# A change to a kernel

A Trainium2 kernel in raw Bass. Each change is traced through the code before it is run; then its result is given, and at the end why.

## The inputs

From the reference program:

~~~python
D_MODEL = 1024
BATCH = 1
SEQ = 256
DEPTH = 2
N_MIXERS = 2
CONV_WIDTH = 3
ATTN_GROUPS = ((128, 1), (512, 4), (2048, 16))
N_GROUPS = len(ATTN_GROUPS)
HEADS_PER_GROUP = 5
HEAD_DIM = 64
ATTN_WIDTH = N_GROUPS * HEADS_PER_GROUP * HEAD_DIM
ROPE_THETA = 10000.0
D_FF = 2816
N_EXPERTS = 8
TOP_K = 2
D_FF_EXPERT = 2816
RMS_EPS = 1e-6
N_EVEN = (DEPTH + 1) // 2
N_ODD = DEPTH // 2
CTX_LEN = 256
GRID_W = 64
N_EVEN_2 = (DEPTH + 1) // 2
N_ODD_2 = DEPTH // 2
EPS = 1e-6
ML_HEADS = 4
ML_DQK = 128
ML_DV = 128
ML_CHUNK = 64
ML_QK_W = ML_HEADS * ML_DQK
ML_W = ML_HEADS * ML_DV
ML_GATES = 4 * ML_HEADS
GLA_HEADS = 4
GLA_DK = 64
GLA_DV = 128
GLA_LR = 16
GLA_TAU = 16.0
GLA_CHUNK = 32
GLA_QK_W = GLA_HEADS * GLA_DK
GLA_W = GLA_HEADS * GLA_DV
MIX_W = ML_W + GLA_W
IN_SIZES = (ML_QK_W, ML_QK_W, ML_W, ML_W, ML_GATES, GLA_QK_W, GLA_QK_W, GLA_W, GLA_W, 2 * GLA_LR)
IN_WIDTH = sum(IN_SIZES)
RW_HEAD = 64
RW_HEADS = D_MODEL // RW_HEAD
RW_DECAY_LR = 64
RW_A_LR = 64
def setup_inputs(seed=0):
    out = dict(first_inputs(seed))
    for name, value in second_inputs(seed + 1).items():
        if name != "x":
            out[name + "_2"] = value
    return out
def setup_inputs(seed=0):
    import zlib
    import numpy as np
    out = dict(_drawn_inputs(seed))
    spreads = {}
    factors = {'ffn_conv_b_2': 6.811,
     'ev_conv_b_2': 33.261,
     'ev_gla_b_2': 4.989,
     'ev_head_g_2': 64.0,
     'rw_w1_2': 8.0,
     'rw_w2_2': 8.0,
     'rw_a0_2': 4.938,
     'rw_a1_2': 5.036,
     'rw_a2_2': 4.935}
    for name, (base, spread) in spreads.items():
        noise = np.random.default_rng([zlib.crc32(name.encode()), seed]).standard_normal(out[name].shape)
        drawn = base * np.exp(spread * noise) if base else spread * noise
        out[name] = jnp.asarray(drawn.astype(out[name].dtype))
    for name, factor in factors.items():
        out[name] = (out[name] * factor).astype(out[name].dtype)
    return out
~~~

## The kernel

This version passes the check below. Parts that the changes do not touch are left out, as marked.

~~~python
import numpy as np
import concourse.bass as bass
from concourse import mybir
F32 = mybir.dt.float32
I32 = mybir.dt.int32
U32 = mybir.dt.uint32
ALU = mybir.AluOpType
ACT = mybir.ActivationFunctionType
AX = mybir.AxisListType
P = 128
D = 1024
KD = D // P
S = 256
T = 2 * S
F = 2816
KF = F // P
# ... lines 17 to 19 left out
EPS = 1e-6
RING = 11
UT = 16
EXPERT_UNITS = (2 * KF * KD + KF * KD) // UT
LAT = slice(S, T)
CTX = slice(0, S)
GRID_W = 64
CH = 64
NB = T // P
# ... lines 29 to 34 left out
    at, out = 0, {}
# ... lines 36 to 46 left out
WIDE = 512
class Signal:
    def __init__(self, nc, name):
        self.sem = nc.alloc_semaphore(name)
        self.base = 0
    def at(self, n):
        return self.base + n
class Share:
    def __init__(self, sem, base):
        self.sem, self.base = sem, base
    def at(self, n):
        return self.base + n
class Link:
    def __init__(self, signal, eng):
        self.s, self.eng, self.n, self.turn, self.per = signal, eng, 0, None, 0
# ... lines 62 to 70 left out
    def mark(self, ins):
        ins.then_inc(self.s.sem, 1)
        self.n += 1
    def wait(self):
        self.eng.wait_ge(self.s.sem, self.value())
# ... lines 76 to 79 left out
    def close(self):
        self.s.base += self.n
class Kernel:
    def __init__(self, nc, aps):
# ... lines 84 to 86 left out
        self.X = sb("X", [P, KD, T])
        self.H = sb("H", [P, KD, T])
        self.W = sb("W", [P, 16384])
# ... lines 90 to 94 left out
        self.sm = sb("sm", [P, 512])
        self.ps = nc.alloc_psum_tensor("ps", [P, 8, 512], F32)
        c = lambda i, n=1: self.const[:, i * P:(i + n) * P]
        self.ident, self.ones, self.prot = c(0), c(1), c(2)
# ... lines 99 to 101 left out
        self.spread = sb("spread", [P, 744])
        self.hat = sb("hat", [P, 4, P])
# ... lines 104 to 106 left out
        self.unit = 0
        sig = lambda n: Signal(nc, n)
        self.mm = sig("matmul_done")
# ... lines 110 to 115 left out
        self.dvel = sig("dve_order")
# ... lines 117 to 127 left out
    def shared(self, name, n):
        if name not in self.by_name:
            self.by_name[name] = Signal(self.nc, name)
        s = self.by_name[name]
        s.base += n
        return Share(s.sem, s.base - n)
    def v(self, name, i=0, n=1):
        s = VEC[name].start + i
        return self.vec[:, s:s + n]
    def slot(self, u):
# ... lines 138 to 145 stand in the diff
            order += [(1, v), (1, v + 1)]
# ... lines 147 to 156 stand in the diff
            if kind == 0 and 1 <= u < seven:
                self.product[u] = n
# ... lines 159 to 161 left out
            tiles = range(u * UT, min(u * UT + UT, len(owner))) if kind == 0 else ()
# ... lines 163 to 171 left out
        self.total = n
    def at(self, u):
        return self.place[0, u]
# ... lines 175 to 179 left out
def plan(owner):
# ... lines 181 to 193 left out
def gemm(k, pe, n_out, kt, rhs, out, before, signals, first=0, turn=None, rounds=0, plan=None, ada=None, ready=None,
         abreast=1, shared_bank=False, more=None):
    at_first = [o * kt + kk for kk in range(kt) for o in range(abreast)]
    for i in [first + t for t in at_first] + list(range(first + abreast * kt, first + n_out * kt)):
        o, kk = divmod(i - first, kt)
        u, p = divmod(i, UT)
        at = u if plan is None else plan.at(u)
# ... lines 201 to 209 left out
        mm = pe.matmul(out(o), lhsT=k.ring[:, k.slot(at), p * P:(p + 1) * P], rhs=rhs(kk),
                       start=kk == 0 and not (shared_bank and o % 2), stop=kk == kt - 1, skip_group_check=shared_bank)
# ... lines 212 to 216 left out
class Modulation:
    def __init__(self, k, groups, c, width, bank, done=None):
        self.k, self.groups, self.c, self.width, self.bank = k, groups, c, width, bank
        self.done = done or k.mm
        self.units = groups * KD // 4
        self.at = 7 if width == 1 else 22
        part = self.at + 32
        first = 0 if width == 1 else 312
        self.spread = k.spread[:, first:first + KD * part].rearrange("p (k n) -> p k n", k=KD)
# ... lines 226 to 239 left out
class Several:
    def __init__(self, *each):
        self.each = each
        self.units = sum(m.units for m in each)
        self.done = each[0].done if each else None
    def unit(self, pe, place, v):
        for m in self.each:
            if v < m.units:
                return m.unit(pe, place, v)
            v -= m.units
class Filling:
    def __init__(self, k, ada, place):
        self.k, self.ada, self.place, self.given = k, ada, place, 0
        self.done, self.base = ada.done, ada.done.base
        self.done.base += ada.units
# ... lines 255 to 258 left out
    def refill(self, sp, first=0, n=None):
# ... lines 260 to 264 left out
    def wait(self, eng, n=None):
        eng.wait_ge(self.done.sem, self.base + (self.ada.units if n is None else n))
# ... lines 267 to 273 left out
            def unit(u):
                sp.dma_start(k.ring[:, u, :], k.a["weights"][u]).then_inc(k.w_in[u], 16)
            sp.dma_start(k.vec[:, :], k.a["vectors"]).then_inc(vec_in.sem, 16)
            unit(0)
            sp.dma_start(k.X[:, :, LAT], k.a["tokens"][:, :, LAT]).then_inc(k.dma.sem, 16)
# ... lines 279 to 314 left out
    def __init__(self, k, ada, rows, tail):
        self.k, self.ada, self.rows, self.tail = k, ada, rows, tail
        self.copied, self.turned, self.taken = (k.shared("modulation_" + n, 1) for n in ("copied", "turned", "taken"))
        self.n = ada.width * ada.groups
    def scalar(self, act):
        act.activation(self.rows, self.k.ps[:, self.ada.bank, :], ACT.Copy).then_inc(self.copied.sem, 1)
# ... lines 321 to 329 left out
    def vector(self, dve):
        k = self.k
        link = Link(k.dvel, dve)
        dve.wait_ge(self.turned.sem, self.turned.at(1))
        self.tail(dve, link, k.ps[:, 5, 0:4 * self.n].rearrange("p (s o h) -> p o s h", s=4, h=self.ada.width))
        link.close()
        dve.sem_inc(self.taken.sem, 1)
# ... lines 337 to 347 left out
def finish1(k, ada, i, rows, late=None):
# ... lines 349 to 353 left out
        own = min(ada.groups, 6)
# ... lines 355 to 371 left out
def ada1(k, bank, groups=6, done=None):
    return Modulation(k, groups, 0, 1, bank, done)
def ada2(k, bank, done=None):
    return Modulation(k, 12, 8, 2, bank, done)
class Rms:
    COLUMNS, SPREAD = 4, 5
    def __init__(self, k, name, blocks, at, squares=KD):
        self.k, self.blocks = k, blocks
        self.squares = k.shared(f"{name}_squares", squares)
        self.sums, self.mean, self.root, self.inverse, self.spread = (
            k.shared(f"{name}_{n}", 1) for n in ("sums", "mean", "root", "inverse", "spread"))
        self.own = slice(min(blocks), max(blocks) + 1)
        self.r = k.sm[:, at:at + NB]
        self.first = True
    def add_up(self, pe, x, blocks):
        for n, b in enumerate(blocks):
            mm = pe.matmul(self.k.ps[:, self.COLUMNS, b:b + 1], lhsT=x[:, n * P:(n + 1) * P], rhs=self.k.ones[:, 0:1],
                           start=self.first, stop=True, skip_group_check=True)
            self.first = False
        return mm
    def invert(self, dve):
        own = self.own
        dve.wait_ge(self.sums.sem, self.sums.at(1))
        dve.tensor_scalar(self.r[:, own], self.k.ps[:, self.COLUMNS, own], 1.0 / D, EPS, ALU.mult, ALU.add).then_inc(self.mean.sem, 1)
        dve.wait_ge(self.root.sem, self.root.at(1))
        dve.reciprocal(self.r[:, own], self.r[:, own]).then_inc(self.inverse.sem, 1)
        dve.wait_ge(self.spread.sem, self.spread.at(1))
    def take_root(self, act):
        act.wait_ge(self.mean.sem, self.mean.at(1))
        act.activation(self.r[:, self.own], self.r[:, self.own], ACT.Sqrt).then_inc(self.root.sem, 1)
# ... lines 402 to 407 left out
class ContextSums:
    def __init__(self, k):
        self.k = k
        self.tiles = [k.W[:, 12288 + S * i:12288 + S * (i + 1)] for i in range(KD)]
        self.squares, self.added, self.sums = (k.shared(f"context_{n}", c) for n, c in (("squares", KD), ("added", KD - 1), ("sums", 1)))
        self.kept = k.sm[:, 420:422]
    def scalar(self, act):
        for i in range(KD):
            act.activation(self.tiles[i], self.k.X[:, i, CTX], ACT.Square).then_inc(self.squares.sem, 1)
    def pool(self, pool):
        for i in range(1, KD):
# ... lines 419 to 421 left out
            pool.tensor_tensor(self.tiles[0], self.tiles[0], self.tiles[i], ALU.add).then_inc(self.added.sem, 1)
    def tensor(self, pe):
        k = self.k
        pe.wait_ge(self.added.sem, self.added.at(KD - 1))
        for b in range(2):
            mm = pe.matmul(k.ps[:, 3, b:b + 1], lhsT=self.tiles[0][:, b * P:(b + 1) * P], rhs=k.ones[:, 0:1], start=True, stop=True)
        mm.then_inc(self.sums.sem, 1)
    def vector(self, dve):
        dve.wait_ge(self.sums.sem, self.sums.at(1))
        dve.tensor_copy(self.kept, self.k.ps[:, 3, 0:2])
class Beside(Rms):
    def __init__(self, k, cols, sq, total):
        super().__init__(k, "beside", range(cols.start // P, cols.stop // P), 400)
        self.added = k.shared("beside_added", KD - 2)
        n = cols.stop - cols.start
        self.sq, self.total = [x[:, 0:n] for x in sq], total[:, 0:n]
    def square(self, act, o, src):
        if o >= 2:
            act.wait_ge(self.added.sem, self.added.at(max(1, o - 2)))
        act.activation(self.sq[o % 2], src, ACT.Square).then_inc(self.squares.sem, 1)
    def add(self, pool):
        for o in range(1, KD - 1):
            pool.wait_ge(self.squares.sem, self.squares.at(o + 1))
            if o > 1:
                pool.wait_ge(self.added.sem, self.added.at(o - 1))
            pool.tensor_tensor(self.total, self.sq[0] if o == 1 else self.total, self.sq[o % 2], ALU.add)\
                .then_inc(self.added.sem, 1)
    def add_tiles(self, pe):
        pe.wait_ge(self.added.sem, self.added.at(KD - 2))
# ... lines 451 to 456 stand in the diff
        self.halves = [(h, c) for h, c in enumerate((CTX, LAT)) if c.start >= cols.start and c.stop <= cols.stop]
        self.normed, self.h = k.shared("normed", KD), k.shared("input_ready", KD)
    def tensor(self, pe):
        self.rms.add_tiles(pe)
        self.rms.to_all(pe)
    def vector(self, dve):
        k, cols = self.k, self.cols
        self.rms.invert(dve)
        for i in range(KD):
            dve.tensor_tensor(k.H[:, i, cols], k.X[:, i, cols], k.ps[:, Rms.SPREAD, cols], ALU.mult).then_inc(self.normed.sem, 1)
    def scalar(self, act):
        k = self.k
        self.rms.take_root(act)
        for i in range(KD):
            act.wait_ge(self.normed.sem, self.normed.at(i + 1))
            for h, c in self.halves:
                ins = act.activation(k.H[:, i, c], k.H[:, i, c], ACT.Identity, scale=self.scale(i, h), bias=self.shift(i, h))
            ins.then_inc(self.h.sem, 1)
# ... lines 475 to 518 stand in the diff
        self.g, self.pairs = g, pairs
        self.paired, self.first_spread, self.changed = k.shared("paired", 1), k.shared("first_spread", 1), k.shared("changed", KD)
        self.before = k.sm[:, 400:404]
        self.six, self.context, self.part = k.sm[:, 402:408], k.sm[:, 420:422], k.sm[:, 416:418]
        self.sums_of_x = k.sm[:, 408:412]
    def tensor(self, pe):
        k, rms = self.k, self.rms
        pe.wait_ge(self.paired.sem, self.paired.at(1))
        rms.add_up(pe, self.pairs[0], rms.blocks)
        pe.wait_ge(rms.squares.sem, rms.squares.at(2 * KD))
        rms.add_up(pe, self.pairs[KD - 1], rms.blocks).then_inc(rms.sums.sem, 1)
# ... lines 530 to 534 left out
    def vector(self, dve):
        k, rms, part = self.k, self.rms, self.part
        columns = k.ps[:, Rms.COLUMNS, :]
        link = Link(k.dvel, dve)
        dve.tensor_scalar(rms.r[:, 0:2], self.context, 1.0 / D, EPS, ALU.mult, ALU.add)
        total = self.pairs[0]
        for i in range(1, KD - 1):
            dve.wait_ge(rms.squares.sem, rms.squares.at(2 * i + 2))
# ... lines 543 to 553 left out
        spread = k.ps[:, Rms.SPREAD, :]
# ... lines 555 to 568 left out
        k, rms = self.k, self.rms
# ... lines 570 to 582 left out
def parts2(k, layer, which):
    m, v = k.mod2, 3 * which
    return lambda t, h: m[:, layer, (v + 1) * 8 + t, h:h + 1], lambda t, h: m[:, layer, v * 8 + t, h:h + 1]
class Gate:
    def __init__(self, k, layer, which, cols):
        self.k, self.layer, self.which, self.cols = k, layer, which, cols
        self.g = k.sm[:, 0:16].rearrange("p (t h) -> p t h", h=2)
        self.known = k.shared("gate_known", 1)
        self.halves = [(h, c) for h, c in enumerate((CTX, LAT)) if c.start >= cols.start and c.stop <= cols.stop]
    def vector(self, dve):
        v = 3 * self.which + 2
        dve.tensor_tensor(self.g, self.k.mod2[:, self.layer, v * 8:v * 8 + 8, :],
                          self.k.v("norm_g2", self.layer * 32 + (2 * self.which + 1) * 8, 8).unsqueeze(2).to_broadcast([P, 8, 2]),
                          ALU.mult).then_inc(self.known.sem, 1)
    def out(self, act, Y, o, src):
        act.wait_ge(self.known.sem, self.known.at(1))
        for h, c in self.halves:
            own = slice(c.start - self.cols.start, c.stop - self.cols.start)
# ... lines 601 to 630 left out
    n_out, h, units = 24, S // 2, 12
# ... lines 632 to 634 left out
    unit_done, out_done, signals, total = p.unit_done, p.out_done, p.signals, p.total
    done = {("C21", 0): 8, ("C12", 0): 8, ("first", 0): 2}
    for n, name in enumerate(("S1", "S3", "S2", "S4")):
        done[name, 1] = n + 1
    for n, name in enumerate(("T1", "T3", "T2", "T4")):
        done[name, 0] = n + 5
# ... lines 641 to 647 left out
    seven = Seven(k, p, k.H[:, :, LAT], S, (n_out + 8) * S, done)
    seven.top = lambda u: Z[:, CONV_ORDER[2 * u], h:S]
    seven.bottom = lambda u: Z[:, CONV_ORDER[2 * u + 1], :]
# ... lines 651 to 654 left out
            sp.dma_start(k.X[:, :, CTX], k.a["tokens"][:, :, CTX]).then_inc(k.dma.sem, 16)
# ... lines 656 to 664 left out
                pe.wait_ge(k.act.sem, k.act.at(done["first", u - 1]))
# ... lines 666 to 692 left out
                dve.wait_ge(k.act.sem, k.act.at(done["first", u]))
# ... lines 694 to 723 left out
def stage_out_residual(k, x, gate, rms, finishes, context=None):
    nc = k.nc
    unit_done, out_done, signals, total = plan([i // KD for i in range(8 * KD)])
# ... lines 727 to 767 left out
        self.k, self.plan, self.h, self.done = k, plan, n // 2, done
        h = self.h
        self.B = lambda a, b: B[:, 4 * a - 4:4 * a, h * b - h:h * b]
        free = [at]
# ... lines 772 to 774 left out
        self.T = [None] + [take(4 * h).rearrange("p (k t) -> p k t", k=4) for _ in range(4)]
        self.S = [take(4 * WIDE).rearrange("p (s n) -> p s n", s=4) for _ in range(2)]
        self.x1, self.u2, self.u3, self.c12 = ([take(h), take(h)] for _ in range(4))
        self.up = [take(n), take(n)]
# ... lines 779 to 788 left out
        k, S, T, B, done = self.k, self.S[u % 2], self.T, self.B, self.done
        A = self.quarter(u)
        place = self.plan.at(u)
# ... lines 792 to 796 left out
        after = lambda name, u: pe.wait_ge(k.dve.sem, k.dve.at(done[name, u]))
# ... lines 798 to 816 left out
        k, T, B, done = self.k, self.T, self.B, self.done
# ... lines 818 to 824 left out
        k, S, done = self.k, self.S[u % 2], self.done
        A = self.quarter(u)
        place = self.plan.at(u)
# ... lines 828 to 837 left out
        k, done, h = self.k, self.done, self.h
# ... lines 839 to 856 left out
    owner = [t // KD for t in range(2 * KF * KD)] + [2 * KF + t // KF for t in range(KD * KF)]
    p = Plan(owner, ada.units, seven=KF)
    unit_done, out_done, signals, total = p.unit_done, p.out_done, p.signals, p.total
# ... lines 860 to 862 left out
    done = {("A", 0): 9}
    for n, name in enumerate(("S1", "S3", "S2", "S4")):
        done[name, 1] = n + 1
    for n, name in enumerate(("T1", "T3", "T2", "T4")):
        done[name, 0] = n + 5
# ... lines 868 to 880 left out
    seven = Seven(k, p, k.H[:, :, LAT], S, 7680, done)
# ... lines 882 to 891 left out
                pe.wait_ge(k.act.sem, k.act.at(done["first", u - 1]))
# ... lines 893 to 939 left out
                    dve.wait_ge(k.act.sem, k.act.at(done["first", u]))
# ... lines 941 to 968 left out
def stage_attention(k, pre, ada):
    nc = k.nc
    W = k.W
# ... lines 972 to 981 left out
    owner = [t // KD for t in range(16 * KD)] + [16 + u for u in range(4) for _ in range(UT)]
# ... lines 983 to 1198 left out
class Moe:
    def __init__(self, k):
        W = k.W
# ... lines 1202 to 1347 left out
class Slot:
    def __init__(self, k, moe, turn, mm, act, dve, weights, landed):
# ... lines 1350 to 1352 left out
        W = k.W
# ... lines 1354 to 1659 left out
class SecondSlots:
    def __init__(self, k, moe, gate, unit0):
        self.k, self.moe, self.gate, self.unit0 = k, moe, gate, unit0
        self.uses = [len(range(s, EXPERT_UNITS, 4)) for s in range(4)]
        self.side = k.W[:, 8192:16384].rearrange("p (s n) -> p s n", s=4)
# ... lines 1665 to 1688 left out
    def scalar(self, act):
        self.turns(act, lambda t: self.slot(t).scalar(act))
    def vector(self, dve):
        self.turns(dve, lambda t: self.slot(t).vector(
            dve, dve.value_load(self.moe.over[0:1, bass.ds(t, 1)], min_val=0, max_val=2 * NE - 1), self.gate))
def stage_square(k, cols, Y, gate, rms):
    nc = k.nc
    n = cols.stop - cols.start
    unit_done, out_done, signals, total = plan([i // KD for i in range(8 * KD)])
    with nc.Block() as block:
# ... lines 1699 to 1702 left out
        def _(pe):
            def before(o):
# ... lines 1705 to 1713 stand in the diff
        @block.scalar
        def _(act):
            for o in range(8):
                act.wait_ge(k.mm.sem, k.mm.at(out_done[o]))
                rms.square(act, o, k.ps[:, o % 4, 0:n])
                gate.out(act, Y, o, k.ps[:, o % 4, 0:n]).then_inc(k.act.sem, 1)
# ... lines 1720 to 1733 stand in the diff
    rows = S // GRID_W
    gate = Gate(k, layer, 1, cols)
    def up(dve, f):
        dve.wait_ge(k.mm.sem, k.mm.at(out_done[2 * f + 1]))
        dve.wait_ge(k.act.sem, k.act.at(f + 1))
        dve.tensor_tensor(A[:, f, :], k.ps[:, (2 * f + 1) % 4, 0:n], conv[:, f % 2, 0:n],
                          ALU.mult).then_inc(k.dve.sem, 1)
    with nc.Block() as block:
# ... lines 1742 to 1745 left out
        def _(pe):
            pre.tensor(pe)
            def before(o):
                if o >= 4:
# ... lines 1750 to 1756 stand in the diff
                    pe.wait_ge(k.act.sem, k.act.at(KF + o - 3))
                if o == 7 and finish:
# ... lines 1759 to 1764 stand in the diff
            gate.vector(dve)
            link = Link(k.dvel, dve)
            for f in range(KF):
                y, x = conv[:, f % 2, 0:n], k.ps[:, (2 * f) % 4, 0:n]
                w = lambda a, b: k.v("fcw", layer * 9 * KF + (3 * a + b) * KF + f)
                dve.wait_ge(k.mm.sem, k.mm.at(out_done[2 * f]))
# ... lines 1771 to 1789 left out
                    else:
                        ins.then_inc(k.dve.sem, 1)
# ... lines 1792 to 1797 stand in the diff
        @block.gpsimd
        def _(pool):
# ... lines 1800 to 1802 left out
        def _(act):
# ... lines 1804 to 1807 left out
            for o in range(8):
                act.wait_ge(k.mm.sem, k.mm.at(out_done[down0 + o]))
# ... lines 1810 to 1812 left out
                gate.out(act, Y, o, k.ps[:, o % 4, 0:n]).then_inc(k.act.sem, 1)
                if o == 5 and finish:
                    act.wait_ge(k.mm.sem, k.mm.at(unit_done[p.place[1, ada.units - 1]]))
# ... lines 1816 to 1824 left out
class Even:
    def __init__(self, k):
        W = k.W
# ... lines 1828 to 1839 left out
        free = lambda i: W[:, 10240 + i * T:10240 + (i + 1) * T]
        self.rows, self.w2, self.I, self.F, self.e, self.B = (self.gate[:, i, :] for i in range(6))
        self.L = [[free(0), free(1)], [free(2), free(3)]]
def stage_even_project(k, ev, pre, slots):
    nc = k.nc
    n_out = 21
    owner = [i // KD for i in range(n_out * KD)]
    unit_done, out_done, signals, total = plan(owner)
# ... lines 1848 to 1857 left out
    with nc.Block() as block:
# ... lines 1859 to 1865 left out
        def _(pe):
# ... lines 1867 to 1873 left out
            def before(o):
# ... lines 1875 to 1914 left out
        def _(dve):
# ... lines 1916 to 1951 left out
            def decays(j):
                one = k.ones[:, 0:1]
                for z in range(2):
                    L, C = ev.L[j][z], ev.C[j][z]
# ... lines 1956 to 2059 left out
def stage_even_mix(k, ev, done):
# ... lines 2061 to 2087 left out
    with nc.Block() as block:
# ... lines 2089 to 2228 left out
        def _(act):
            def decay(n):
                j, l, z = steps[n]
                C, E, D = ev.C[j][z], mx.E[n % 2], mx.D[n % 2]
# ... lines 2233 to 2298 left out
            def scale(i):
                act.wait_ge(sem["rstd"], 1 if i < EARLY else 2)
                for t in range(NB):
                    y = ev.qk[:, order[i], block_at(t)]
                    ins = act.activation(y, y, ACT.Copy, scale=ev.rstd[:, 4 * i + t:4 * i + t + 1])
                ins.then_inc(sem["scaled_act"], 1)
# ... lines 2305 to 2359 left out
            def scale(i):
                pool.wait_ge(sem["rstd"], 1 if i < EARLY else 2)
                y = ev.qk[:, order[i], :].rearrange("p (b d) -> p b d", b=NB)
                pool.tensor_tensor(y, y, ev.rstd[:, 4 * i:4 * i + 4].unsqueeze(2).to_broadcast([P, NB, P]),
                                   ALU.mult).then_inc(sem["scaled_pool"], 1)
# ... lines 2365 to 2370 left out
        def _(dve):
# ... lines 2372 to 2423 left out
            def normalise(u):
                h, z = divmod(u, 2)
                dve.wait_ge(sem["av"], u + 1)
                both = ps[:, 2:4, 0:258].rearrange("p a (t c) -> p a t c", t=2)
# ... lines 2428 to 2448 left out
            def inverse(i):
# ... lines 2450 to 2488 left out
def halves_of(x):
    return [x[:, 0:T], x[:, T:2 * T]]
def block2_even(k, slots):
    both = slice(0, T)
    ev = Even(k)
    first = AfterFirst(k, *parts2(k, 0, 0), [k.W[:, T * i:T * (i + 1)] for i in range(KD)], lambda t: k.v("final_g", t))
    done = stage_even_project(k, ev, first, slots)
# ... lines 2496 to 2508 stand in the diff
    XX = k.W[:, 0:4096].rearrange("p (o t) -> p o t", o=KD)
    XB = [k.W[:, 4096 * (b + 1):4096 * (b + 2)].rearrange("p (o t) -> p o t", o=KD) for b in range(2)]
    out = k.W[:, 12288:14336].rearrange("p (o t) -> p o t", o=4)
    owner = [i // KD for i in range(27 * KD)]
    unit_done, out_done, signals, total = plan(owner)
# ... lines 2514 to 2519 stand in the diff
        def _(sp):
            refill(k, sp, unit_done, 14, ahead=14)
        @block.tensor
        def _(pe):
            pre.tensor(pe)
            for n in range(6):
                first_o = 0 if n == 0 else last[n - 1] + 1
# ... lines 2527 to 2540 stand in the diff
                if quarter % 2 == 0:
                    pieces = [(x[:, 1:S], h[:, 0:S - 1])]
# ... lines 2543 to 2547 left out
                dve.wait_ge(turned.sem, turned.at(i + 1))
                for n, (a, b) in enumerate(pieces):
                    dve.tensor_tensor(a, a, b, ALU.add).then_inc(shifted.sem, 1)
            def mixed(n, i):
# ... lines 2552 to 2566 stand in the diff
                for i in range(KD):
                    mixed(n, i)
        @block.gpsimd
        def _(pool):
# ... lines 2571 to 2583 stand in the diff
                act.wait_ge(k.mm.sem, k.mm.at(out_done[o]))
                act.activation(k.X[:, 2 * (o - 24):2 * (o - 24) + 2, CTX],
                               k.ps[:, o % 4, :].rearrange("p (a t) -> p a t", a=2), f).then_inc(k.act.sem, 1)
            act.wait_ge(k.mm.sem, k.mm.at(out_done[26]))
            act.activation(k.X[:, 5, CTX], k.ps[:, 2, LAT], ACT.Sigmoid).then_inc(k.act.sem, 1)
# ... lines 2589 to 2594 left out
class Scan:
    TILES = 8
    SA, U, Y = (3, 4), (5, 6), 7
    def __init__(self, k):
# ... lines 2599 to 2607 left out
        blocks = lambda x: x.rearrange("p (n t) -> p n t", t=CH)
# ... lines 2609 to 2654 left out
def stage_rwkv(k):
# ... lines 2656 to 2658 left out
    E = float(np.exp(-0.5))
# ... lines 2660 to 2702 left out
            def place(z, i):
                c = sc.chunk(z, i)
                return c, c // 2, half(c % 2)
# ... lines 2706 to 3148 left out
def block2_rwkv(k, pre):
    stage_rwkv_project(k, pre)
# ... lines 3151 to 3161 stand in the diff
    first, second, third, fourth = ada1(k, 6, 4), ada1(k, 6, 8), ada1(k, 6), ada1(k, 7, done=k.between)
    fifth = ada2(k, 6, done=k.between)
    beside = lambda at: Beside(k, LAT, halves_of(k.W[:, at:at + 2 * T]), k.W[:, at + 2 * T:at + 3 * T])
# ... lines 3165 to 3168 left out
    finish = finish1(k, second, 1, k.W[:, 0:WIDE], late=0)
# ... lines 3170 to 3185 left out
def tiles(w):
    kk, n = w.shape
    kp, np_ = -(-kk // P) * P, -(-n // P) * P
    if (kp, np_) != (kk, n):
        w = np.pad(w, ((0, kp - kk), (0, np_ - n)))
    return w.reshape(kp // P, P, np_ // P, P).transpose(2, 0, 1, 3)
# ... lines 3192 to 3200 left out
    w = np.pad(w, ((0, 0), (0, np_ - n)))
    return w.reshape(KD, P, np_ // 256, 256).transpose(2, 1, 0, 3).reshape(-1, P, KD * 256)
# ... lines 3203 to 3211 stand in the diff
    gu = np.stack([tiles(g), tiles(u)], axis=1).reshape(-1, P, P)
    return units(np.concatenate([gu, tiles(d).reshape(-1, P, P)]))
# ... lines 3214 to 3226 left out
def layout(i):
# ... lines 3228 to 3234 left out
    for g in range(NE // 4):
        e = slice(4 * g, 4 * g + 4)
        up = np.stack([i["moe_w_gate"][0, e], i["moe_w_up"][0, e]], axis=2)
        up = up.reshape(4, 2, 4, P, 2, F // S, S).transpose(5, 1, 0, 3, 2, 4, 6)
# ... lines 3239 to 3259 left out
    rows, bias = np.zeros((D, P), np.float32), np.zeros((P, 1), np.float32)
    bg = i["ev_b_gates_2"][0]
    for z in range(2):
        rows[:, 32 * z:32 * z + 16] = glr[:, 16 * z:16 * z + 16]
        for n, at in enumerate((64 + 32 * z, 80 + 32 * z)):
            c = slice(8 * z + 4 * n, 8 * z + 4 * n + 4)
            rows[:, at:at + 4], bias[at:at + 4, 0] = mg[:, c], bg[c]
    up = lambda l: np.split(i["ffn_w_up_2"][l], 2, axis=1)
# ... lines 3268 to 3274 stand in the diff
                                          i["rw_g1_2"][0]], axis=1))),
              units(tiles(i["rw_w_o_2"][0])),
              swiglu_units(*up(1), i["ffn_w_down_2"][1])]
# ... lines 3278 to 3317 left out
def kernel(**inputs):
# ... lines 3319 to 3323 left out
    aps = {n: nc.dram_tensor(n, a.shape, mybir.dt.from_np(a.dtype), kind="ExternalInput").ap() for n, a in arrays.items()}
    aps["out"] = nc.dram_tensor("out", (P, KD, S), F32, kind="ExternalOutput").ap()
# ... lines 3326 to 3329 left out
~~~

## The check

Each version is built for the chip and then run in the instruction-level simulator with its race detector on. The run must end, and the outputs must be finite and agree with the reference within bounds. A version can fail by a data race, a semaphore race, a deadlock, NaN or inf, wrong values, a read of memory that it has not written, or a refusal by the build. The simulator fills memory that was never written with NaN and refuses most reads of bytes that still belong to an earlier tile.

## Change 1, to the kernel above

~~~diff
--- before.py
+++ after.py
@@ -138,8 +138,8 @@
         return (self.unit + u) % RING
     def landed(self, u):
         return 16 * ((self.unit + u) // RING + 1)
-def weave(units, more):
-    order, v = [], 0
+def weave(units, more, early=0):
+    order, v = [(1, i) for i in range(early)], early
     for u in range(units):
         order.append((0, u))
         while v + 2 <= min(more, more * (u + 1) // (units - 2 if units > 2 * KD else units)):
@@ -147,10 +147,10 @@
             v += 2
     return order + [(1, i) for i in range(v, more)]
 class Plan:
-    def __init__(self, owner, more=0, seven=0):
+    def __init__(self, owner, more=0, seven=0, early=0):
         self.product = {}
         self.units = -(-len(owner) // UT)
-        self.order = weave(self.units, more)
+        self.order = weave(self.units, more, early)
         self.place = {x: i for i, x in enumerate(self.order)}
         self.unit_done, self.out_done, self.signals, n = [], {}, set(), 0
         for kind, u in self.order:
@@ -451,6 +451,53 @@
         self.add_up(pe, self.total, self.blocks)
         pe.wait_ge(self.squares.sem, self.squares.at(KD))
         self.add_up(pe, self.sq[1], self.blocks).then_inc(self.sums.sem, 1)
+class Ahead(Beside):
+    SUMS = 7
+    def __init__(self, k, cols, sq, total, xy, yy):
+        super().__init__(k, cols, sq, total)
+        n = cols.stop - cols.start
+        self.cols, self.n = cols, n
+        self.crossed, self.cross_sums = k.shared("crossed", 4), k.shared("cross_sums", 1)
+        self.xy, self.yy = [x[:, 0:n] for x in xy], [x[:, 0:n] for x in yy]
+        self.first_cross = True
+    def cross(self, dve, link, o, Y):
+        y = Y[:, o, 0:self.n]
+        at = 2 if o == 0 else o % 2
+        for t, x in ((self.xy, self.k.X[:, o, self.cols]), (self.yy, y)):
+            ins = dve.tensor_tensor(t[at], x, y, ALU.mult)
+            if o == KD - 1:
+                ins.then_inc(self.crossed.sem, 1)
+            else:
+                link.mark(ins)
+        if 1 <= o < KD - 1:
+            link.wait()
+            for t in (self.xy, self.yy):
+                ins = dve.tensor_tensor(t[2], t[2], t[at], ALU.add)
+                if o == KD - 2:
+                    ins.then_inc(self.crossed.sem, 1)
+                else:
+                    link.mark(ins)
+        if o < KD - 2:
+            link.wait()
+    def cross_up(self, pe, x, at):
+        for n, b in enumerate(self.blocks):
+            mm = pe.matmul(self.k.ps[:, self.SUMS, at + b:at + b + 1], lhsT=x[:, n * P:(n + 1) * P], rhs=self.k.ones[:, 0:1],
+                           start=self.first_cross, stop=True, skip_group_check=True)
+            self.first_cross = False
+        return mm
+    def add_totals(self, pe):
+        pe.wait_ge(self.added.sem, self.added.at(KD - 2))
+        self.add_up(pe, self.total, self.blocks)
+        pe.wait_ge(self.crossed.sem, self.crossed.at(2))
+        self.cross_up(pe, self.xy[2], 0)
+        self.cross_up(pe, self.yy[2], NB)
+    def add_last(self, pe):
+        pe.wait_ge(self.squares.sem, self.squares.at(KD))
+        self.add_up(pe, self.sq[1], self.blocks).then_inc(self.sums.sem, 1)
+        pe.wait_ge(self.crossed.sem, self.crossed.at(3))
+        self.cross_up(pe, self.xy[1], 0)
+        pe.wait_ge(self.crossed.sem, self.crossed.at(4))
+        self.cross_up(pe, self.yy[1], NB).then_inc(self.cross_sums.sem, 1)
 class Norm:
     def __init__(self, k, cols, scale, shift, rms):
         self.k, self.cols, self.scale, self.shift, self.rms = k, cols, scale, shift, rms
@@ -475,44 +522,67 @@
     def ready(self, eng, i):
         eng.wait_ge(self.h.sem, self.h.at(i + 1))
 class AfterY(Norm):
-    def __init__(self, k, cols, scale, shift, before, sq, Y):
-        super().__init__(k, cols, scale, shift, Rms(k, "after", range(cols.start // P, cols.stop // P), 404))
+    def __init__(self, k, cols, scale, shift, before, Y):
+        super().__init__(k, cols, scale, shift, Rms(k, "after", range(cols.start // P, cols.stop // P), 404, squares=0))
+        self.rms.SPREAD = 7
         self.before, self.Y, self.n = before, Y, cols.stop - cols.start
-        self.sq = [x[:, 0:self.n] for x in sq]
-        self.part, self.changed, self.summed = k.shared("part", KD), k.shared("changed", KD // 2), k.shared("summed", KD - 1)
-        self.odd = k.shared("odd_changed", KD // 2)
+        self.part, self.changed, self.odd = k.shared("part", KD), k.shared("changed", KD // 2), k.shared("odd_changed", KD // 2)
+        self.sums_of_x, self.tail = k.sm[:, 408:412], k.sm[:, 412:416]
     def tensor(self, pe):
-        self.before.add_tiles(pe)
+        self.before.add_last(pe)
         self.before.to_all(pe)
-        for i in range(KD):
-            pe.wait_ge(self.rms.squares.sem, self.rms.squares.at(i + 1))
-            mm = self.rms.add_up(pe, self.sq[i % 2], self.rms.blocks)
-            mm.then_inc(self.rms.sums.sem if i == KD - 1 else self.summed.sem, 1)
         self.rms.to_all(pe)
-    def vector(self, dve):
-        k, cols, Y = self.k, self.cols, self.Y
-        self.before.invert(dve)
-        for i in range(KD + 1):
+    def vector(self, dve, then=lambda i: None, later=0):
+        k, cols, Y, before, rms = self.k, self.cols, self.Y, self.before, self.rms
+        own = rms.own
+        link = Link(k.dvel, dve)
+        before.cross(dve, link, KD - 1, Y)
+        dve.wait_ge(before.sums.sem, before.sums.at(1))
+        dve.tensor_scalar(before.r[:, own], k.ps[:, Rms.COLUMNS, own], 1.0 / D, EPS, ALU.mult, ALU.add).then_inc(before.mean.sem, 1)
+        dve.wait_ge(before.root.sem, before.root.at(1))
+        dve.reciprocal(before.r[:, own], before.r[:, own]).then_inc(before.inverse.sem, 1)
+        dve.wait_ge(before.inverse.sem, before.inverse.at(1))
+        dve.wait_ge(before.cross_sums.sem, before.cross_sums.at(1))
+        x, tail, r = self.sums_of_x[:, own], self.tail[:, own], before.r[:, own]
+        both = k.ps[:, Ahead.SUMS, 0:2 * NB].rearrange("p (s b) -> p s b", s=2)
+        link(dve.tensor_tensor(tail, both[:, 1, own], r, ALU.mult))
+        link(dve.scalar_tensor_tensor(tail, both[:, 0, own], 2.0, tail, ALU.mult, ALU.add))
+        link(dve.tensor_tensor(tail, tail, r, ALU.mult))
+        link(dve.tensor_tensor(x, x, tail, ALU.add))
+        dve.tensor_scalar(rms.r[:, own], x, 1.0 / D, EPS, ALU.mult, ALU.add).then_inc(rms.mean.sem, 1)
+        dve.wait_ge(rms.root.sem, rms.root.at(1))
+        dve.reciprocal(rms.r[:, own], rms.r[:, own]).then_inc(rms.inverse.sem, 1)
+        dve.wait_ge(before.spread.sem, before.spread.at(1))
+        for i in range(KD + 2 + later):
             if i < KD:
                 dve.tensor_tensor(Y[:, i, 0:self.n], Y[:, i, 0:self.n], k.ps[:, Rms.SPREAD, cols], ALU.mult).then_inc(self.part.sem, 1)
-            if i % 2:
+            if i % 2 and i < KD:
                 dve.wait_ge(self.part.sem, self.part.at(i))
                 dve.tensor_tensor(k.X[:, i - 1, cols], k.X[:, i - 1, cols], Y[:, i - 1, 0:self.n], ALU.add).then_inc(self.changed.sem, 1)
-        super().vector(dve)
+            j = i - 2
+            if 0 <= j < KD:
+                done = self.odd if j % 2 else self.changed
+                dve.wait_ge(done.sem, done.at(j // 2 + 1))
+                if j == 0:
+                    dve.wait_ge(rms.spread.sem, rms.spread.at(1))
+                dve.tensor_tensor(k.H[:, j, cols], k.X[:, j, cols], k.ps[:, rms.SPREAD, cols], ALU.mult).then_inc(self.normed.sem, 1)
+            then(j)
+        link.close()
     def pool(self, pool):
         k, cols = self.k, self.cols
         for i in range(1, KD, 2):
             pool.wait_ge(self.part.sem, self.part.at(i + 1))
             pool.tensor_tensor(k.X[:, i, cols], k.X[:, i, cols], self.Y[:, i, 0:self.n], ALU.add).then_inc(self.odd.sem, 1)
-    def scalar(self, act):
+    def scalar(self, act, then=lambda i: None):
+        k = self.k
         self.before.take_root(act)
+        self.rms.take_root(act)
         for i in range(KD):
-            done = self.odd if i % 2 else self.changed
-            act.wait_ge(done.sem, done.at(i // 2 + 1))
-            if i >= 2:
-                act.wait_ge(self.summed.sem, self.summed.at(i - 1))
-            act.activation(self.sq[i % 2], self.k.X[:, i, self.cols], ACT.Square).then_inc(self.rms.squares.sem, 1)
-        super().scalar(act)
+            act.wait_ge(self.normed.sem, self.normed.at(i + 1))
+            for h, c in self.halves:
+                ins = act.activation(k.H[:, i, c], k.H[:, i, c], ACT.Identity, scale=self.scale(i, h), bias=self.shift(i, h))
+            ins.then_inc(self.h.sem, 1)
+            then(i)
 class AfterFirst(Norm):
     def __init__(self, k, scale, shift, pairs, g):
         super().__init__(k, slice(0, T), scale, shift, Rms(k, "after", range(NB), 404, squares=2 * KD))
@@ -1705,9 +1775,15 @@
                 if o >= 4:
                     pe.wait_ge(k.act.sem, k.act.at(o - 3))
             gemm(k, pe, 8, KD, lambda kk: k.H[:, kk, cols], lambda o: k.ps[:, o % 4, 0:n], before, signals)
+            rms.add_totals(pe)
         @block.vector
         def _(dve):
             gate.vector(dve)
+            link = Link(k.dvel, dve)
+            for o in range(KD - 1):
+                dve.wait_ge(k.act.sem, k.act.at(o + 1))
+                rms.cross(dve, link, o, Y)
+            link.close()
         @block.gpsimd
         def _(pool):
             rms.add(pool)
@@ -1720,14 +1796,14 @@
     k.mm.base += total
     k.act.base += 8
     k.unit += U_SQ
-def stage_conv_ffn(k, layer, cols, Y, ada, pre, rms, finish=None):
+def stage_conv_ffn(k, layer, cols, Y, ada, pre, rms, finish=None, ahead=True):
     nc = k.nc
     n = cols.stop - cols.start
     both = n == T
     A = k.W[:, 0:KF * n].rearrange("p (o t) -> p o t", o=KF)
     conv = k.W[:, 15360:15360 + 2 * T].rearrange("p (b t) -> p b t", b=2)
     owner = [t // KD for t in range(2 * KF * KD)] + [2 * KF + t // KF for t in range(KD * KF)]
-    p = Plan(owner, ada.units)
+    p = Plan(owner, ada.units, early=min(KD, ada.units))
     unit_done, out_done, signals, total = p.unit_done, p.out_done, p.signals, p.total
     down0 = 2 * KF
     lat0 = n - S
@@ -1750,7 +1826,8 @@
                     f = o // 2 - 2
                     pe.wait_ge(k.dve.sem, k.dve.at(conv_done(f) if o % 2 == 0 else up_done(f)))
             gemm(k, pe, down0, KD, lambda kk: k.H[:, kk, cols], lambda o: k.ps[:, o % 4, 0:n], before, signals,
-                 plan=p, ada=ada, ready=pre.ready)
+                 plan=p, ada=ada, ready=pre.ready, abreast=2,
+                 more=(lambda kk: ada.unit(pe, p.place[1, kk], kk)) if ada.units else None)
             def before_down(o):
                 pe.wait_ge(k.dve.sem, k.dve.at(down0))
                 if o >= 4:
@@ -1759,6 +1836,8 @@
                     finish.tensor(pe)
             gemm(k, pe, 8, KF, lambda kk: A[:, kk, :], lambda o: k.ps[:, o % 4, 0:n], before_down,
                  signals, first=down0 * KD, plan=p, ada=ada)
+            if ahead:
+                rms.add_totals(pe)
         @block.vector
         def _(dve):
             pre.vector(dve)
@@ -1792,6 +1871,9 @@
                 if f > 0:
                     up(dve, f - 1)
             up(dve, KF - 1)
+            for o in range(KD - 1 if ahead else 0):
+                dve.wait_ge(k.act.sem, k.act.at(KF + o + 1))
+                rms.cross(dve, link, o, Y)
             link.close()
             if finish:
                 finish.vector(dve)
@@ -2496,13 +2578,16 @@
     stage_even_mix(k, ev, done)
     Y = k.W[:, 11264:15360].rearrange("p (o t) -> p o t", o=KD)
     free = halves_of(k.W[:, 15360:16384])
-    rms = Beside(k, both, halves_of(k.W[:, 0:2 * T]), k.W[:, 2 * T:3 * T])
+    tiles = lambda x: ([x(i) for i in range(3)], [x(i) for i in range(3, 6)])
+    beside_square = tiles(lambda i: k.W[:, (3 + i) * T:(4 + i) * T])
+    rms = Ahead(k, both, halves_of(k.W[:, 0:2 * T]), k.W[:, 2 * T:3 * T], *beside_square)
     stage_square(k, both, Y, Gate(k, 0, 0, both), rms)
     ada = ada2(k, 6)
-    pre = AfterY(k, both, *parts2(k, 0, 1), rms, free, Y)
-    rms = Beside(k, both, free, k.hat[:, :, :].rearrange("p a b -> p (a b)"))
+    pre = AfterY(k, both, *parts2(k, 0, 1), rms, Y)
+    beside_ffn = tiles(lambda i: k.H[:, 1 + i, :])
+    rms = Ahead(k, both, free, k.hat[:, :, :].rearrange("p a b -> p (a b)"), *beside_ffn)
     stage_conv_ffn(k, 0, both, Y, ada, pre, rms, finish2(k, ada, 1, k.H[:, 0, :]))
-    return AfterY(k, both, *parts2(k, 1, 0), rms, free, Y)
+    return AfterY(k, both, *parts2(k, 1, 0), rms, Y)
 RW_ORDER = (0, 2, 3, 1, 4, 5)
 def stage_rwkv_project(k, pre):
     nc = k.nc
@@ -2514,6 +2599,7 @@
     last = [7, 15, 23, 24, 25, 26]
     tokens = lambda n: LAT if n in (0, 5) else slice(0, T)
     rows = S // GRID_W
+    place = lambda o: k.ps[:, o // 2, (o % 2) * S:(o % 2) * S + S]
     turned, shifted = k.shared("turned", KD), k.shared("shifted", 2 * KD)
     with nc.Block() as block:
         @block.sync
@@ -2527,14 +2613,15 @@
                 def before(o, n=n, first_o=first_o):
                     if n:
                         pe.wait_ge(k.dve.sem, k.dve.at(8 * n + 8))
-                    if first_o + o >= 4:
                         pe.wait_ge(k.act.sem, k.act.at(first_o + o - 3))
+                if n == 0:
+                    gemm(k, pe, KD, KD, lambda kk: XB[0][:, kk, LAT], place, before, signals, abreast=KD, shared_bank=True,
+                         ready=lambda eng, kk: eng.wait_ge(k.dve.sem, k.dve.at(kk + 1)))
+                    continue
                 gemm(k, pe, last[n] - first_o + 1, KD, lambda kk, n=n: XB[n % 2][:, kk, tokens(n)],
-                     lambda o, n=n, f=first_o: k.ps[:, (f + o) % 4, tokens(n)], before, signals, first=first_o * KD,
-                     ready=(lambda eng, kk: eng.wait_ge(k.dve.sem, k.dve.at(kk + 1))) if n == 0 else None)
+                     lambda o, n=n, f=first_o: k.ps[:, (f + o) % 4, tokens(n)], before, signals, first=first_o * KD)
         @block.vector
         def _(dve):
-            pre.vector(dve)
             def shift(i):
                 quarter = i // 2
                 x, h = XX[:, i, :], k.H[:, i, :]
@@ -2552,15 +2639,13 @@
                 c = tokens(n)
                 dve.scalar_tensor_tensor(XB[n % 2][:, i, c], XX[:, i, c], k.v("mu", RW_ORDER[n] * 8 + i), k.H[:, i, c],
                                          ALU.mult, ALU.add).then_inc(k.dve.sem, 1)
-            for i in range(KD + 2):
-                if i < KD:
-                    pre.ready(dve, i)
-                    dve.tensor_scalar(XX[:, i, :], k.H[:, i, :], -1.0, None, ALU.mult).then_inc(turned.sem, 1)
-                if 1 <= i <= KD:
-                    shift(i - 1)
-                if i >= 2:
-                    dve.wait_ge(shifted.sem, shifted.at(2 * (i - 2) + 2))
-                    mixed(0, i - 2)
+            def then(j):
+                if 1 <= j <= KD:
+                    shift(j - 1)
+                if 2 <= j <= KD + 1:
+                    dve.wait_ge(shifted.sem, shifted.at(2 * (j - 2) + 2))
+                    mixed(0, j - 2)
+            pre.vector(dve, then, later=2)
             for n in range(1, 6):
                 if n >= 2:
                     dve.wait_ge(k.mm.sem, k.mm.at(out_done[last[n - 2]]))
@@ -2571,13 +2656,16 @@
             pre.pool(pool)
         @block.scalar
         def _(act):
-            pre.scalar(act)
+            def then(i):
+                pre.ready(act, i)
+                act.activation(XX[:, i, :], k.H[:, i, :], ACT.Copy, scale=-1.0).then_inc(turned.sem, 1)
+            pre.scalar(act, then)
             for o in range(24):
-                act.wait_ge(k.mm.sem, k.mm.at(out_done[o]))
+                act.wait_ge(k.mm.sem, k.mm.at(out_done[o | 1 if o < KD else o]))
                 if o >= 4:
                     act.wait_ge(k.stored[o % 4], 16 * (o // 4))
                 c = tokens(o // 8)
-                act.activation(out[:, o % 4, c], k.ps[:, o % 4, c], ACT.Copy).then_inc(k.act.sem, 1)
+                act.activation(out[:, o % 4, c], place(o) if o < KD else k.ps[:, o % 4, c], ACT.Copy).then_inc(k.act.sem, 1)
                 act.wait_ge(k.act.sem, k.act.at(o + 1))
                 act.dma_start(k.a["rkv"][o % 8, :, o // 8, c], out[:, o % 4, c]).then_inc(k.stored[o % 4], 16)
             for o, f in ((24, ACT.Tanh), (25, ACT.Copy)):
@@ -3151,11 +3239,13 @@
     stage_rwkv(k)
     Y = k.W[:, 11264:15360].rearrange("p (o t) -> p o t", o=KD)
     free = halves_of(k.W[:, 15360:16384])
-    rms = Beside(k, LAT, halves_of(k.W[:, 0:2 * T]), k.W[:, 2 * T:3 * T])
+    tiles = lambda x: ([x(i) for i in range(3)], [x(i) for i in range(3, 6)])
+    beside_square = tiles(lambda i: k.W[:, (3 + i) * T:(4 + i) * T])
+    rms = Ahead(k, LAT, halves_of(k.W[:, 0:2 * T]), k.W[:, 2 * T:3 * T], *beside_square)
     stage_square(k, LAT, Y, Gate(k, 1, 0, LAT), rms)
-    pre = AfterY(k, LAT, *parts2(k, 1, 1), rms, free, Y)
+    pre = AfterY(k, LAT, *parts2(k, 1, 1), rms, Y)
     rms = Beside(k, LAT, free, k.hat[:, :, :].rearrange("p a b -> p (a b)"))
-    stage_conv_ffn(k, 1, LAT, Y, Several(), pre, rms)
+    stage_conv_ffn(k, 1, LAT, Y, Several(), pre, rms, ahead=False)
     stage_last(k, Y, rms)
 def block1(k):
     gate = lambda i: (lambda o: k.mod1[:, i, 16 + o:17 + o])
@@ -3203,9 +3293,9 @@
 def wide_units(w):
     n = w.shape[1]
     return w.reshape(2, 4, P, n // WIDE, WIDE).transpose(3, 0, 2, 1, 4).reshape(-1, P, 4 * WIDE)
-def woven(own, *more):
+def woven(own, *more, early=0):
     more = np.concatenate(more)
-    return np.stack([more[u] if kind else own[u] for kind, u in weave(len(own), len(more))])
+    return np.stack([more[u] if kind else own[u] for kind, u in weave(len(own), len(more), early)])
 def cols(v):
     return np.ascontiguousarray(v).reshape(-1, P).T
 def swiglu_units(g, u, d):
@@ -3268,7 +3358,7 @@
     parts += [units(tiles(np.concatenate([rows, mq, mk, gq, gk, mo, gg], axis=1))),
               moving(np.concatenate([mv, gv], axis=1)),
               units(tiles(i["ev_w_out_2"][0])),
-              woven(swiglu_units(*up(0), i["ffn_w_down_2"][0]), wide_units(i["w_mod_2"][1]))]
+              woven(swiglu_units(*up(0), i["ffn_w_down_2"][0]), wide_units(i["w_mod_2"][1]), early=KD)]
     h64 = lambda w: np.pad(w, ((0, 0), (0, 64)))
     parts += [units(tiles(np.concatenate([i["rw_w_rkv_2"][0, 0], i["rw_w_rkv_2"][0, 1], i["rw_w_rkv_2"][0, 2],
                                           i["rw_w1_2"][0, 0], i["rw_w1_2"][0, 1], h64(i["rw_a1_2"][0]),
~~~

### Trace

1. Hunks in order.
- `weave`, `Plan`, `woven`: `early` puts that many modulation units first, on both the kernel and the host side.
- New `Ahead(Beside)`: sums of x·y and y·y, PSUM bank 7 columns 0..7, shares `crossed` (4) and `cross_sums` (1).
- `AfterY`: squares of the new X removed; sums updated in `sm[408:412]`, `tail` at `sm[412:416]`; its spread moves to bank 7; X and H updates interleaved.
- `stage_square`, `stage_conv_ffn`: cross loops on the vector engine, `add_totals` on the tensor engine, `abreast=2` with `more`.
- `block2_even`, `block2_rwkv`: six scratch tiles for each `Ahead`, in W or H.
- `stage_rwkv_project`: first eight outputs abreast, in half banks 0..3; the negation moves to the scalar engine; `then` callbacks.
- `layout`: `early=KD`.

2. Do the woven weights agree with the plan? `ada2` has 12·8//4 = 24 units. The host's `wide_units` gives 6144/512·2 = 24. Both call `weave` with early 8: the kernel by `min(KD, ada.units)`, the host by `early=KD`. `v` starts at 8 and the tail is `range(v, more)`, so each unit appears once. In layer 1, `Several()` has 0 units, so early is 0 and the host's third part is not woven. The orders match.

3. Ring of 11: places 0..7 are modulation and place 8 is own unit 0, which holds both outputs 0 and 1 (16 tiles). Abreast 2 therefore needs one own slot. `more` passes `p.place[1, kk]`, kk 0..7, in ring order. Signals at tiles 7 and 15 both fall at kk=7, output 0 first, so their mutual order is kept. The counts also need modulation unit 7 to increment before tile 7. Where `gemm` calls `more` is in left-out lines; the printed lines do not settle it.

4. `cross`, run by hand. At o=0, `at = 2`: products go straight into `xy[2]`, `yy[2]`, two marks, then a wait. At o=1 products land in index 1; the link wait precedes the adds, and another wait follows. At o=3 index 1 is rewritten, after the o=1 adds were waited for. At o=6 index 0 is used; the adds increment `crossed` to 1 and 2. At o=7, in the next block, index 1 products give 3 and 4. Total 4 equals the share. The tensor engine waits at 2, then 3, then 4, so each tile is finished before its matmul reads it. Index 1 was last read by the o=5 adds, waited for since 5 < 6.

5. Is Y[:, o] ready? `stage_square` waits `k.act.at(o + 1)`, and `gate.out(...).then_inc(k.act.sem, 1)` comes once per o. In the feed-forward stage the offset is KF, matching `KF + o - 3` in its PSUM wait. This closes.

6. Scratch. W tiles occupy 1536:4608, beyond squares 0:1024 and total 1024:1536, below Y at 11264. In the next stage `xy[1]` is W[2048:2560] and `yy[1]` W[3584:4096], later A[:,4] and A[:,7]. A is written only after `out_done` of matmuls queued behind `pre.tensor`, and matmuls complete in program order by the Trainium skill's TensorE page. For the other set, H[:,1..6] is written after the down outputs begin, when every up matmul has read H; `finish2` uses H[:,0]. In the following stage H[:,2] and H[:,5] are overwritten only after `before.cross_sums.at(1)`.

7. PSUM accumulation. The first matmul into bank 7 starts with `start=True` and clears the bank; later columns find clear bits and overwrite, then accumulate, as the Trainium skill's PSUM page states for one opening group. Bank 4 works the same through `self.first`; between `add_totals` and `add_last` there is only the block boundary. When does the new spread overwrite bank 7? `rms.to_all` follows `rms.inverse`, which the vector engine raises after reading both sums. `to_all` is left out; `add_up` uses `self.COLUMNS`, but whether `to_all` takes the instance's `SPREAD` is not shown.

8. The algebra: Σ(x+ry)² = Σx² + r(2Σxy + rΣy²). The four linked instructions compute yy·r, +2·xy, ·r, +x. Each takes at most one PSUM tensor, and r is waited for through `inverse`. Y already carries the gate, and X gains Y·r, so the factors agree. For LAT, `own` is 2:4 and the matmul columns are b=2,3 and 6,7, read as `both[:, s, own]`. They match.

9. Who first writes `sums_of_x`? `AfterFirst` names the same `sm[:, 408:412]`, four wide; its writing lines are left out, as are later uses of `sm`. Should it hold something else, the values would be wrong. No printed line contradicts it, and the shared name and slot fit carrying the sums from there.

10. `AfterY.vector` loop, feed-forward: i=0 scales Y[0]; i=1 scales Y[1], waits part 1, adds X[0]; i=2 waits `changed.at(1)` and rms spread, writes H[0]; i=3 waits `odd.at(1)`, Pool needing part 2 only. Last, i=9, j=7 waits `odd.at(4)`, Pool needing part 8, given at i=7. No cycle. Pool's write of X[:,7] follows part 8, itself after `cross_sums`, so the o=7 product has read X. The scalar engine takes `before.mean` then `rms.mean`, in the vector engine's order.

11. Projection: `later=2` runs j from −2 to 9; shift(0) at j=1 waits for turned 1, which needs normed 1, given at j=0. mixed(0,7) comes at j=9. XB[0] is W[4096:8192], clear of Y; XB[1] overlaps Y[:,0..1] but is written after the whole loop. `out` overlaps Y[:,2..5] but waits for matmuls that need all eight mixes. These overlaps are ordered.

12. Half banks: at kk=0, output 0 clears bank 0, then output 1 writes without start onto clear bits. The reader waits on `out_done[o | 1]`, so no write remains in that bank. Reuse at n=1: bank 0 waits act 5 (needs 2), bank 1 act 6 (needs 4), bank 2 act 7 (needs 6), bank 3 act 8 (needs 8). The wait is enough in each.

13. Deadlock at the tail of the feed-forward? `finish.vector` now follows cross(6), which needs act KF+7, whose matmul precedes `before_down(7)`. `finish.tensor` holds back only output 7 and the `rms.add_totals` behind it. No cycle in the printed lines. Each `Link` closes before the next opens.

14. Weighing: all printed accesses are ordered and the sums agree. The riskiest new access is the read of `sm[:, 408:412]`, backed only by `AfterFirst`'s `self.sums_of_x = k.sm[:, 408:412]`; the place of `more` comes next. Among new PSUM accesses the riskiest is bank 7 reused for the spread, closed by `rms.to_all` following `rms.inverse`. No fault follows from the printed code, so the forecast is a pass.

Verdict before the run: it passes the check (chance of passing: 72 in 100).

### Result

The version passed the check.

## Why change 1 passed

A near version failed with a data race:

~~~text
PsumBankConflict: PSUM bank conflict (core 0): Activation READ(ps) and the earlier PE WRITE(ps) both use PSUM bank 0, partitions 0-31, and nothing orders them: the earlier instruction is PE instruction #5857 and engine Activation is only synchronized with PE instructions through #5856.
Prior Instruction I-14658 :  PE Matmult out=[dt.float32@ps_set+256:[[4096, 128], [1, 256]]] in=[dt.float32@W_set+7936:[[16384, 128], [1, 256]], dt.float32@ring_set+10112:[[22528, 128], [1, 128]]] start_tensor_calc=False stop_tensor_calc=True tile_size=(128, 128) tile_position=(0, 0)  update:S[matmul_done]++1
[cut]
~~~

From that version to this one:

~~~diff
--- before.py
+++ after.py
@@ -2662,5 +2662,5 @@
             pre.scalar(act, then)
             for o in range(24):
-                act.wait_ge(k.mm.sem, k.mm.at(out_done[o]))
+                act.wait_ge(k.mm.sem, k.mm.at(out_done[o | 1 if o < KD else o]))
                 if o >= 4:
                     act.wait_ge(k.stored[o % 4], 16 * (o // 4))
@@ -3294,7 +3294,7 @@
     n = w.shape[1]
     return w.reshape(2, 4, P, n // WIDE, WIDE).transpose(3, 0, 2, 1, 4).reshape(-1, P, 4 * WIDE)
-def woven(own, *more):
+def woven(own, *more, early=0):
     more = np.concatenate(more)
-    return np.stack([more[u] if kind else own[u] for kind, u in weave(len(own), len(more))])
+    return np.stack([more[u] if kind else own[u] for kind, u in weave(len(own), len(more), early)])
 def cols(v):
     return np.ascontiguousarray(v).reshape(-1, P).T
@@ -3359,5 +3359,5 @@
               moving(np.concatenate([mv, gv], axis=1)),
               units(tiles(i["ev_w_out_2"][0])),
-              woven(swiglu_units(*up(0), i["ffn_w_down_2"][0]), wide_units(i["w_mod_2"][1]))]
+              woven(swiglu_units(*up(0), i["ffn_w_down_2"][0]), wide_units(i["w_mod_2"][1]), early=KD)]
     h64 = lambda w: np.pad(w, ((0, 0), (0, 64)))
     parts += [units(tiles(np.concatenate([i["rw_w_rkv_2"][0, 0], i["rw_w_rkv_2"][0, 1], i["rw_w_rkv_2"][0, 2],
~~~

The change packs two outputs into one PSUM bank: `place` puts outputs 0 and 1 in the halves of bank 0, and with `abreast=KD` both finish at kk=7. The scalar engine copies output 0 out of that bank, so it needs output 1 finished too. The line that ensures this is `out_done[o | 1 if o < KD else o]`.

The near version waited on `out_done[o]`. Its message shows a PE write at `ps_set+256`, the second half of bank 0. The operand `W_set+7936` is 4096 + 7·512 + 256, that is XB[0], kk=7, LAT. The ring offset 10112 is slot 4, tile 15 of a unit, which fits output 1's last tile. Activation was synchronized only through #5856, likely output 0's last matmul; the write is #5857. Disjoint columns do not help: the rule, in the message and in the Trainium skill's PSUM page, goes by bank and partitions.

With the change, even outputs wait for their odd neighbour, and odd ones already wait for themselves. Reuse at n=1 needs act 5 to 8, where the two reads of each bank need 2, 4, 6 and 8. Before the change each output had a bank of its own until the wait on `k.act` let the bank be reused, `k.ps[:, (f + o) % 4, ...]`, so its own signal protected the read.

On a chip. No chip run of this version is shown, and a pass in the simulator leaves that open.

The trace in hindsight. The forecast was right. Step 12 decided it: "The reader waits on `out_done[o | 1]`, so no write remains in that bank", the wait whose absence the near version's message reports. Step 14 ranks `sm[:, 408:412]`, `more` and bank 7 as the risks and leaves out the half banks, where the near version failed.

Step 3 (where `gemm` calls `more`), step 7 (which SPREAD `to_all` takes) and step 9 (who writes `sums_of_x`) rested on left-out lines. The pass settles all three for the simulator: the counts met, no bank conflict arose on bank 7, and the values agreed.

To carry over. When a change packs several matmul outputs into one PSUM bank on the same 32-partition quadrants and computes them abreast, check that each engine reading the bank waits for the last write to any of these outputs, not only for its own output's signal.
